# A change to a kernel

A Trainium2 kernel in Tile. Each change is traced through the code before it is run; then its result is given, and at the end why.

## The inputs

From the reference program:

~~~python
D_MODEL = 2048
BATCH = 1
SEQ = 512
DEPTH = 2
DEC_BATCH = 8
DEC_SEQ = 8
PAST_LEN = 2048
PAGE_SIZE = 128
HEAD_DIM = 128
MEM_HEADS = 4
MEM_WIDTH = MEM_HEADS * HEAD_DIM
N_MEM = 256
MIX_WIDTH = D_MODEL - MEM_WIDTH
N_A_LAYERS = DEPTH // 2
N_B_LAYERS = DEPTH - N_A_LAYERS
CONV_CH = MIX_WIDTH
CONV_WIDTH = 31
B_GROUPS = ((128, 1), (512, 4), (2048, 16))
N_GROUPS = len(B_GROUPS)
B_HEADS_PER_GROUP = MIX_WIDTH // (N_GROUPS * HEAD_DIM)
B_HEADS = N_GROUPS * B_HEADS_PER_GROUP
B_OUT = B_HEADS_PER_GROUP * HEAD_DIM
REL_BUCKETS = 32
REL_MAX_DIST = max(w for w, _ in B_GROUPS)
Q_BLOCK = 128
LN_EPS = 1e-5
ALPHA = (2 * DEPTH) ** 0.25
BETA = (8 * DEPTH) ** -0.25
NEG_INF = -1e30
A_IN_WIDTH = 3 * CONV_CH + 2 * MEM_WIDTH
B_IN_WIDTH = B_HEADS * HEAD_DIM + B_OUT + 2 * MEM_WIDTH
kernel_name = 'yoco_conformer_dilated_attn_decoder_step'
_drawn_inputs = setup_inputs
def setup_inputs(seed: int = 0) -> dict:
    key = jax.random.key(seed)
    ks = iter(jax.random.split(key, 32))
    f32 = jnp.float32
    def nrm(shape, scale):
        return jax.random.normal(next(ks), shape, f32) * scale
    kv_scale = jnp.array([1.0, BETA], f32)
    inp = {}
    inp['x_prompt'] = nrm((BATCH, SEQ, D_MODEL), 1.0)
    inp['x_sample'] = nrm((DEC_BATCH, DEC_SEQ, D_MODEL), 1.0)
    inp['state_conv'] = nrm((N_A_LAYERS, DEC_BATCH, CONV_WIDTH - 1, CONV_CH), 0.5)
    for g, (w, _) in enumerate(B_GROUPS):
        inp['state_kv_g%d' % g] = nrm((DEC_BATCH, min(w, PAST_LEN), 2, B_HEADS_PER_GROUP, HEAD_DIM), 1.0) * kv_scale[None, None, :, None, None]
    inp['cache_mem_kv'] = nrm((DEPTH, DEC_BATCH, N_MEM, 2, MEM_HEADS, HEAD_DIM), 1.0) * kv_scale[None, None, None, :, None, None]
    inp['mem_prompt'] = nrm((BATCH, N_MEM, D_MODEL), 1.0)
    inp['a_w_in'] = nrm((N_A_LAYERS, D_MODEL, A_IN_WIDTH), D_MODEL ** -0.5)
    inp['a_w_dw'] = nrm((N_A_LAYERS, CONV_WIDTH, CONV_CH), CONV_WIDTH ** -0.5)
    inp['a_b_dw'] = nrm((N_A_LAYERS, CONV_CH), 0.01)
    inp['a_cn_g'] = 1.0 + nrm((N_A_LAYERS, CONV_CH), 0.01)
    inp['a_cn_b'] = nrm((N_A_LAYERS, CONV_CH), 0.01)
    inp['a_w_out'] = nrm((N_A_LAYERS, CONV_CH + MEM_WIDTH, D_MODEL), (CONV_CH + MEM_WIDTH) ** -0.5 * BETA)
    inp['b_w_in'] = nrm((N_B_LAYERS, D_MODEL, B_IN_WIDTH), D_MODEL ** -0.5)
    inp['b_w_out'] = nrm((N_B_LAYERS, B_OUT + MEM_WIDTH, D_MODEL), (B_OUT + MEM_WIDTH) ** -0.5 * BETA)
    inp['w_kv_shared'] = (nrm((D_MODEL, 2, B_HEADS * HEAD_DIM), D_MODEL ** -0.5) * kv_scale[None, :, None]).reshape(D_MODEL, 2 * B_HEADS * HEAD_DIM)
    inp['w_mem_kv'] = (nrm((DEPTH, D_MODEL, 2, MEM_WIDTH), D_MODEL ** -0.5) * kv_scale[None, None, :, None]).reshape(DEPTH, D_MODEL, 2 * MEM_WIDTH)
    inp['rel_bias'] = nrm((REL_BUCKETS, B_HEADS), 0.5)
    inp['ln_g'] = 1.0 + nrm((DEPTH, D_MODEL), 0.01)
    inp['ln_b'] = nrm((DEPTH, D_MODEL), 0.01)
    return inp
def setup_inputs(seed=0):
    import zlib
    import numpy as np
    out = dict(_drawn_inputs(seed))
    spreads = {}
    factors = {'cache_mem_kv': 5.265,
     'a_b_dw': 8.0,
     'a_cn_g': 8.0,
     'a_cn_b': 8.0,
     'b_w_in': 4.0,
     'b_w_out': 3.917,
     'rel_bias': 8.0,
     'ln_g': 3.924,
     'ln_b': 3.993}
    for name, (base, spread) in spreads.items():
        noise = np.random.default_rng([zlib.crc32(name.encode()), seed]).standard_normal(out[name].shape)
        drawn = base * np.exp(spread * noise) if base else spread * noise
        out[name] = jnp.asarray(drawn.astype(out[name].dtype))
    for name, factor in factors.items():
        out[name] = (out[name] * factor).astype(out[name].dtype)
    return out
~~~

## The kernel

This version passes the check below. Parts that the changes do not touch are left out, as marked.

~~~python
import math
from collections import deque
from contextlib import ExitStack
import numpy as np
import concourse.bass as bass
import concourse.tile as tile
from concourse import mybir
from concourse._compat import with_exitstack
F32 = mybir.dt.float32
F32R = mybir.dt.float32r
AF = mybir.ActivationFunctionType
OP = mybir.AluOpType
AX = mybir.AxisListType
D = 2048
KT = 16
TP, TS = 512, 64
T = TP + TS
NMEM = 256
HD = 128
CH = 1536
# ... lines 21 to 26 stand in the diff
EPS = 1e-5
SCALE = HD ** -0.5
NEG = -1e30
LOWEST = -3.0e38
W0 = 384
W1 = 256 + 136 + 16
# ... lines 33 to 40 left out
def _onehots():
# ... lines 42 to 51 left out
    near = np.where((z >= 0) & (z % 4 == 0), z // 4, -1)
    g1n = vec(near, 4)
    far = np.where(((127 - y) >= 0) & ((127 - y) % 4 == 0), (127 - y) // 4, -1)
    g2 = vec(far, 16)
    g2s = vec(128 - np.arange(128), 16)
    g2n = vec(np.where(z == 0, 0, -1), 16)
# ... lines 58 to 64 stand in the diff
    U = ctx.enter_context(tc.tile_pool(name="upool", bufs=67))
    wpool = ctx.enter_context(tc.tile_pool(name="wpool", bufs=1))
    spool = ctx.enter_context(tc.tile_pool(name="spool", bufs=24))
    psum = ctx.enter_context(tc.tile_pool(name="psum", bufs=1, space=bass.MemoryType.PSUM))
    names = [0]
    def u(shape, dt=F32, name="u"):
        names[0] += 1
        return U.tile(list(shape), dt, tag="u", name=f"{name}{names[0]}")
    def small(n, name="s"):
        names[0] += 1
        return spool.tile([128, n], F32, tag="s", padded_shape=[128, 8], name=f"{name}{names[0]}")
    def at(shape=(128, 512)):
        names[0] += 1
        return psum.tile(list(shape), F32, tag="at", bufs=4, name=f"at{names[0]}")
    def cast(ap):
        return ap.bitcast(F32)
    consts = cpool.tile([128, 128 + 12 * 31 + 3 * 12 + 4 * 16], F32, name="consts")
    ident = consts[:, 0:128]
    dw = consts[:, 128:500]
    b_dw, cn_g, cn_b = (consts[:, 500 + 12 * i:512 + 12 * i] for i in range(3))
    lng = [consts[:, 536 + 16 * i:552 + 16 * i] for i in range(2)]
    lnb = [consts[:, 568 + 16 * i:584 + 16 * i] for i in range(2)]
    ones = cpool.tile([128, 128], F32, name="ones")
    nc.gpsimd.memset(ones, 1.0)
    eps = cpool.tile([128, 1], F32, name="eps")
    nc.gpsimd.memset(eps, EPS)
    qe = [cpool.tile([128, 512], F32, name=f"qe{i}") for i in range(3)]
    pe = [cpool.tile([128, 512], F32, name=f"pe{i}") for i in range(2)]
    for t_ in qe + pe:
        nc.gpsimd.memset(t_, 0.0)
    def diag(t_, lo=0, n=4):
        return bass.AP(tensor=t_.tensor, offset=t_.offset + lo * 128,
                       ap=[list(t_.ap[0]), [128, n], [40, 4], [1, 8]])
# ... lines 98 to 109 stand in the diff
    def add_quarters(*uns):
        hid = {}
        for un in uns:
            un.qi = {}
        for q in range(uns[0].nk // 4):
            for un in uns:
                if q % 2 == 0:
                    halves.append((un, q // 2))
                    hid[un] = len(halves) - 1
                un.qi[q] = len(quarters)
                quarters.append((un, q, hid[un]))
    def add_unit(*uns):
        add_quarters(*uns)
        n = uns[0].nk // 4
# ... lines 124 to 132 stand in the diff
            for un in (ua, ub):
                for q in range(n):
                    steps.append((un, q, [c], q == n - 1 and c == 1))
    def issue_dma(upto):
        while state["dma"] < min(upto, len(halves)):
# ... lines 138 to 144 stand in the diff
                continue
            if "s" in scopes and i % 3:
                r = scopes["s"][1].tile([128, 1024], F32, tag="raws", bufs=4, name=f"raw{i}")
            else:
                r = wpool.tile([128, 1024], F32, tag="raw", bufs=2, name=f"raw{i}")
            for o in (0, 512) if i < 2 else ():
                nc.sync.dma_start(r[:, o:o + 512], un.slab[:, o:o + 512])
                if i == o == 0:
                    ld_x(0)
            if i >= 2:
                nc.sync.dma_start(r, un.slab[:, h * 1024:(h + 1) * 1024])
            raws[i] = [r[:, 0:512], r[:, 512:1024]]
            state["dma"] += 1
    def issue_hi(upto):
        while state["hi"] < min(upto, len(quarters)):
            i = state["hi"]
            un, q, hidx = quarters[i]
# ... lines 162 to 169 stand in the diff
                lo = None
            nc.scalar.copy(hi, r)
            splits[i] = (hi, lo, r)
            state["hi"] += 1
    def issue_split(upto):
        while state["split"] < min(upto, len(quarters)):
            i = state["split"]
            issue_hi(i + 1)
            hi, lo, r = splits[i]
            if lo is None:
                lo = wpool.tile([128, 512], F32R, tag="wl", bufs=4, name=f"wl{i}")
# ... lines 181 to 185 left out
        for ln in lanes:
# ... lines 187 to 191 left out
    def one_bg():
        it = bg.popleft()
        while len(it) > 2 and not it[2]():
            stage_lanes()
        c, f = it[:2]
        f()
        state["avail"] -= c
    def drain(lane=None):
        for ln in (lanes if lane is None else [lanes[lane]]):
            while ln:
                for _ in ln.popleft():
                    pass
    def run_steps(upto=None):
        upto = len(steps) if upto is None else upto
        while state["pos"] < upto:
            i = state["pos"]
            un, q, cs, last = steps[i]
            if not hasattr(un, "ps"):
                names[0] += 1
                un.ps = psum.tile([128, 2, 512], F32, tag="pp", bufs=2, name=f"pp{names[0]}")
            qi = un.qi[q]
            issue_split(qi + 1)
            issue_dma(quarters[qi][2] + (6 if "s" in scopes else 4 if un.spare else 2))
            hi, lo = splits[qi]
            for kk in range(4):
                k = q * 4 + kk
                if un.ready:
                    for c in cs:
                        un.ready(k, c)
                w = (hi[:, kk * 128:(kk + 1) * 128], lo[:, kk * 128:(kk + 1) * 128])
                for a, (wi, xs) in enumerate(((0, un.hi), (0, un.lo), (1, un.hi))):
# ... lines 223 to 229 stand in the diff
            top = max(v.qi[w_] for v, w_, _, _ in steps[i:i + 4]) + 1
            issue_hi(top)
# ... lines 232 to 239 stand in the diff
    def finish_evac():
        un = steps[state["pos"] - 1][0]
        if un.evac:
            un.evac(un.ps)
            un.evac = None
            state["avail"] -= un.cost
    C576 = [(0, 288), (288, 288)]
    CPS = [(0, 256), (256, 320)]
    def cols(ps, n=288):
        return ps[:, :, 0:n]
    def two(t_, n=288):
        return t_.rearrange("p (c n) -> p c n", c=2)
    chunk_list = []
    cstate = dict(load=0, use=0, limit=8)
    ctiles = {}
    kvp = [None]
    def open_kv():
        scopes["kv"] = ExitStack()
        kvp[0] = scopes["kv"].enter_context(tc.tile_pool(name="kvpool", bufs=2))
    def open_extra(first=True):
# ... lines 260 to 262 left out
        kvp[0] = scopes["x"].enter_context(tc.tile_pool(name="xpool", bufs=7))
    def close_extra():
        scopes["x"].close()
# ... lines 266 to 269 left out
    def chunk_load():
        while cstate["load"] < min(cstate["use"] + 2, cstate["limit"]):
            i = cstate["load"]
            src = chunk_list[i]
            names[0] += 1
            t_ = kvp[0].tile([128, 2048], F32, tag="kv", bufs=2, name=f"kv{i}")
            nc.gpsimd.dma_start(t_, src)
            ctiles[i] = t_
            cstate["load"] += 1
# ... lines 279 to 281 left out
        t_ = ctiles.pop(i)
# ... lines 283 to 285 left out
        for p_ in range(2):
            for c in range(4):
                chunk_list.append(mc[l_, p_, c])
    for p_ in range(2):
        for c in list(range(1, 13)) + [0] + list(range(13, 26)):
            chunk_list.append(kc[p_, c])
    copies = [(o_rest[i], rest[i]) for i in range(32)] + [(o_kc[p_, c], kc[p_, c]) for p_ in range(2) for c in range(26)]
    copies = [(d[s:s + 64], t_[s:s + 64]) for d, t_ in copies for s in (0, 64)]
    def copy_some():
        if copies:
            nc.sync.dma_start(*copies.pop(0))
    def extra(shape, dt, name):
        names[0] += 1
        return kvp[0].tile(list(shape), dt, tag="x", name=f"{name}{names[0]}")
    def split_f32r(src, shape, name, other=False):
        hi = (extra if other else u)(shape, F32R, name + "h")
        lo = (extra if other else u)(shape, F32R, name + "l")
        nc.scalar.copy(hi, src)
        nc.vector.tensor_tensor(lo, src, cast(hi), op=OP.subtract)
        state["avail"] -= 0.67
        return hi, lo
    def load_mem():
        his, los = [], []
        raw = []
# ... lines 310 to 324 left out
    def mem_kv_units(l, his, los, kt, vt, spill=None):
        def evac(e):
            def f(ps):
                h = e % 4
                if e < 4 and spill is None:
                    if h % 2 == 0:
                        t_ = u([128, 2, NMEM], name="mk")
                        kt[h], kt[h + 1] = t_[:, 0, :], t_[:, 1, :]
                    t_ = kt[h]
                else:
                    t_ = u([128, NMEM], name="mkv")
                nc.scalar.copy(t_, ps[:, 0, :NMEM])
                nc.scalar.dma_start(o_mem[l, e], t_)
                if spill is not None:
                    nc.scalar.dma_start(spill[e], t_)
                elif e >= 4:
                    if h % 2 == 0:
                        v = u([128, 2, 2, HD], name="mv")
                        vt[h], vt[h + 1] = v[:, 0], v[:, 1]
                    def tr():
                        values(t_, vt[h])
                        yield
                    lanes[0].append(tr())
# ... lines 348 to 354 stand in the diff
        for c in range(2):
            p = at()
            nc.tensor.matmul(p[:, :288], ones, s[:, c * 288:(c + 1) * 288], start=True, stop=True)
            ps.append(p)
        return ps
    def mem_prompt(q, kt, vt, h, sink):
        for half in range(2):
            lg = at()
# ... lines 363 to 365 left out
            nm, sm, rs = small(2), small(2), small(2)
            nc.vector.reduce_max(nm, lg.rearrange("p (a n) -> p a n", a=2), axis=AX.X, negate=True)
            P = u([128, 512], name="mp")
            for a in range(2):
                nc.scalar.activation(P[:, a * 256:(a + 1) * 256], lg[:, a * 256:(a + 1) * 256], AF.Exp,
                                     bias=nm[:, a:a + 1], accum_out=sm[:, a:a + 1])
# ... lines 372 to 388 left out
            sink(h, half * 256, 256, o[:, 0:256])
            yield 0.35
    def rows_out(acc, rs, sink, pair):
        ob = u([128, 128], name="ob")
        nc.vector.tensor_scalar(ob, acc[:, 0:128], rs, None, op0=OP.mult)
        yield
        p = at()
        nc.tensor.transpose(p[:, 0:128], ob, ident)
# ... lines 397 to 406 stand in the diff
            for b2 in range(2):
                b = c * 2 + b2
                for g in range(4):
                    nc.tensor.matmul(lg[32 * g:32 * g + 32, 0:256], Q[:, g * 128 + b * 32:g * 128 + b * 32 + 32],
                                     ck[:, g, b2, :], start=(b == 0), stop=(b == 3), tile_position=(0, 32 * g))
            yield
        nm, sm, rs = small(1), small(1), small(1)
        nc.vector.reduce_max(nm, lg[:, 0:256], axis=AX.X, negate=True)
# ... lines 415 to 448 left out
        for _ in range(6):
# ... lines 450 to 454 left out
        for p_ in range(2):
# ... lines 456 to 514 left out
        def f(ps):
            sg[j] = u([128, T], name="sg")
            nc.scalar.activation(sg[j][:, 0:TP].rearrange("p (c n) -> p c n", c=2), cols(ps, 256), AF.Sigmoid)
            nc.scalar.activation(sg[j][:, TP:T], ps[:, 1, 256:320], AF.Sigmoid)
        return f
    def ev_ga(j):
        def f(ps):
# ... lines 522 to 574 left out
            def shift():
                ps_ = colsum(cv)
                cst_["shift"] = u([128, T], name="shift")
                for c in range(2):
                    nc.vector.tensor_scalar(cst_["shift"][:, c * 288:(c + 1) * 288], ps_[c][:, :288], 1.0 / 128, None,
                                            op0=OP.mult)
                yield 0.75
            def shifted():
                nc.vector.tensor_tensor(cv, cv, cst_["shift"], op=OP.subtract)
# ... lines 584 to 588 left out
                    nc.vector.tensor_copy(cst_["s1"], cv)
                    cst_["s2"] = cst_.pop("sq")
                else:
                    nc.vector.tensor_tensor(cst_["s1"], cst_["s1"], cv, op=OP.add)
            def square2():
                nc.vector.tensor_tensor(cst_["s2"], cst_["s2"], cst_.pop("sq"), op=OP.add)
# ... lines 595 to 605 left out
    cath, catl = {}, {}
    def ev_qm(h):
        def f(ps):
            t_ = qm[h] = u([128, T], name="qm")
            nc.scalar.activation(two(t_), cols(ps), AF.Copy, scale=SCALE)
        return f
    def ev_gate(dst, h):
        def f(ps):
            t_ = dst[h] = u([128, T], name="gt")
            nc.scalar.activation(two(t_), cols(ps), AF.Silu)
        return f
    def m_sink(gates, outs, base):
        def f(h, t0, n, src):
            if outs[h] is None:
                outs[h] = u([128, T], name="mo")
            nc.vector.tensor_tensor(outs[h][:, t0:t0 + n], src, gates[h][:, t0:t0 + n], op=OP.mult)
        return f
    def every(n, gen):
        for _ in gen:
            for _ in range(n):
                yield
    def mem_tasks(q, kt, vt, gates, outs, base):
        sink = m_sink(gates, outs, base)
# ... lines 629 to 637 stand in the diff
        for h in range(len(outs)):
            cath[base + h], catl[base + h] = split_f32r(outs[h], [128, T], "cat")
            outs[h] = None
    hooks.setdefault(20, []).append(lambda: lanes[2].append(bias_task()))
    GA, GB, GT, QM, GM = 0, 12, 24, 36, 40
    order = ORDER.split()
    count = dict(qm=0, gm=0, gt=0, p=0)
    seq = []
    for it in order:
# ... lines 647 to 651 left out
        if it in count:
            count[it] += 1
    gt = [None] * NCT
    for it in seq:
# ... lines 656 to 659 left out
        if kind == "mk":
# ... lines 661 to 663 left out
            continue
        row, ev, ch = {"gb": (GB, ev_gb, CPS), "ga": (GA, ev_ga, CPS), "qm": (QM, ev_qm, C576),
                       "gm": (GM, lambda h: ev_gate(gm, h), C576), "gt": (GT, lambda h: ev_gate(gt, h), C576)}[kind]
        un = Unit(wa[row + j], KT, xh, xl, ch, ev(j), x_ready, cost=0.75 if kind == "ga" else 0.0)
        if j or kind not in ("gb", "ga"):
            add_unit(un)
        elif kind == "gb":
            first_ = un
        else:
# ... lines 673 to 697 stand in the diff
            st[key] = [at()[:, 0:288] for _ in range(2)]
            spread(src, st[key])
    def conv_stats():
        yield from rstd_of(cst_, CH)
        for key in ("mean", "rstd"):
            t_ = u([128, T], name="stat")
            for c in range(2):
                nc.scalar.copy(t_[:, c * 288:(c + 1) * 288], cst_[key][c])
            cst_[key] = t_
        cst_["ok"] = True
        yield 0.0
    def conv_out(j):
        z = convs[j]
        def norm():
            nc.vector.tensor_tensor(z, z, cst_["mean"], op=OP.subtract)
            nc.vector.tensor_tensor(z, z, cst_["rstd"], op=OP.mult)
            nc.scalar.activation(z, z, AF.Silu, bias=cn_b[:, j:j + 1], scale=cn_g[:, j:j + 1])
        def gate():
            nc.vector.tensor_tensor(z, z, gt[j], op=OP.mult)
            f_ = extra if j in (6, 7, 8) else u
            cath[j] = f_([128, T], F32R, "cath")
            nc.scalar.copy(cath[j], z)
        def low():
            f_ = extra if j in (6, 7, 8) else u
# ... lines 722 to 734 left out
    rr = [None] * KT
    ln = {}
    def ev_out(e, xhs, xls, key):
        st = ln.setdefault(key, {})
        def f(ps):
            r = rr[e] = u([128, T], name="r")
            nc.vector.scalar_tensor_tensor(two(r), two(cast(xhs[e])), ALPHA, cols(ps), op0=OP.mult, op1=OP.add)
            nc.vector.scalar_tensor_tensor(r, cast(xls[e]), ALPHA, r, op0=OP.mult, op1=OP.add)
            if e == 0:
                ps_ = colsum(r)
                st["shift"] = u([128, T], name="shift")
                for c in range(2):
                    nc.vector.tensor_scalar(st["shift"][:, c * 288:(c + 1) * 288], ps_[c][:, :288], 1.0 / 128, None,
                                            op0=OP.mult)
            nc.vector.tensor_tensor(r, r, st["shift"], op=OP.subtract)
            sq = u([128, T], name="sq")
            nc.scalar.activation(sq, r, AF.Square)
            if e == 0:
                st["s1"] = u([128, T], name="s1")
# ... lines 754 to 761 stand in the diff
        for _ in range(3):
            yield 0.0
# ... lines 764 to 819 stand in the diff
        nc.vector.tensor_tensor(r, r, st["mean"][c], op=OP.subtract)
        nc.vector.tensor_tensor(r, r, st["rstd"][c], op=OP.mult)
        nc.scalar.activation(r, r, AF.Identity, bias=lnb[0][:, e:e + 1], scale=lng[0][:, e:e + 1])
        return r
    klist = [12, 13, 14, 15] + list(range(12))
    class Late:
        def __init__(self, d, order):
            self.d, self.order = d, order
        def __getitem__(self, k):
            return self.d[self.order[k]]
    def cat_ready(k, c):
        while klist[k] not in catl:
# ... lines 832 to 835 left out
    for un in out_a[2:]:
# ... lines 837 to 843 left out
    spill = tc.dram_tile([8, 128, NMEM], F32, name="spill")
# ... lines 845 to 863 left out
    n_fill = len(steps)
    yh, yl = [None] * KT, [None] * KT
# ... lines 866 to 891 left out
        pr, h2 = divmod(h, 2)
        def f(ps):
            if pr not in qn:
                qn[pr] = u([128, 3, 2, TS], name="qn")
            t_ = q_[g, h] = u([128, TP], name="q")
            for r in range(4):
                nc.scalar.activation(cls_view(t_)[:, r], ps_cls(ps)[:, r], AF.Copy, scale=SCALE)
            nc.vector.tensor_scalar(qn[pr][:, g, h2, :], ps[:, 1, 256:320], SCALE, None, op0=OP.mult)
        return f
    def ev_kv(kind, g, h):
        pr, h2 = divmod(h, 2)
        def f(ps):
            new = kn if kind == 0 else vn
            if pr not in new:
                new[pr] = u([128, 2, 3, TS], name="new")
            t_ = u([128, TP], name="kv")
            if g == 0:
                nc.scalar.copy(t_.rearrange("p (c n) -> p c n", c=2), cols(ps, 256))
            else:
                for r in range(4):
                    nc.scalar.copy(cls_view(t_)[:, r], ps_cls(ps)[:, r])
            nc.vector.tensor_copy(new[pr][:, h2, g, :], ps[:, 1, 256:320])
            nc.gpsimd.dma_start(o_kv[kind, g, h], t_)
            if kind == 0:
                k_[g, h] = t_
            else:
                def tr():
                    yield
                    p = at()
                    for b in range(4):
                        nc.tensor.transpose(p[:, b * 128:(b + 1) * 128], t_[:, b * 128:(b + 1) * 128], ident)
                    v = v_[g, h] = u([128, 4, HD], name="vt")
                    nc.scalar.copy(v, p.rearrange("p (b d) -> p b d", b=4))
                    yield
                lanes[2].append(tr())
        return f
    def prompt_attn(h):
        bias = {}
# ... lines 930 to 997 left out
        for i, (c0, n) in enumerate(((0, 320), (320, 512), (832, 512), (1344, 512))):
# ... lines 999 to 1034 left out
        nm, sm, rs = small(1), small(4), small(1)
# ... lines 1036 to 1069 left out
        pv = at()
        nvt = u([128, 512], name="nvt")
        for h2 in range(2):
# ... lines 1073 to 1095 left out
        while not (h in pdone and h // 2 in sdone):
# ... lines 1097 to 1099 left out
        cath[h], catl[h] = split_f32r(oo[h], [128, T], "cat")
        oo[h] = gtb[h] = None
        yield 0.7
    def chain(f, *tasks):
        def g(ps):
            f(ps)
            for lane, t_ in tasks:
                lanes[lane].append(t_)
        return g
# ... lines 1109 to 1113 left out
        def f(ps):
            t_ = qmb[h] = u([128, T], name="qmb")
            nc.scalar.activation(two(t_), cols(ps), AF.Copy, scale=SCALE)
# ... lines 1117 to 1120 left out
    def unit_b(row, ev, ch=CPS):
# ... lines 1122 to 1127 left out
    for pr in range(2):
        hs = (2 * pr, 2 * pr + 1)
        for h in hs:
            for g in range(3):
                ev = ev_q(g, h)
                if h % 2 and g == 2:
                    ev = chain(ev, (1, every(2, sample_keys(pr))))
                add_unit(unit_b(B_Q + g * 4 + h, ev))
        for h in hs:
            for g in range(3):
                ev = ev_kv(0, g, h)
                if h % 2 and g == 2:
                    ev = chain(ev, (1, every(2 - pr, sample_rest(pr))))
                add_unit(unit_b(B_K + g * 4 + h, ev))
        for h in hs:
            for g in range(3):
                ev = ev_kv(1, g, h)
                if g == 2:
                    ev = chain(ev, (0, prompt_attn(h)))
                    if h % 2:
                        ev = chain(ev, (2, mark(pr)))
                add_unit(unit_b(B_V + g * 4 + h, ev))
    for h in range(4):
        add_unit(unit_b(B_GT + h, chain(ev_gate(gtb, h), (2, gate_o(h))), C576))
    n_b = len(steps)
    order_b = [4, 5, 6, 7, 0, 1, 2, 3]
# ... lines 1154 to 1164 stand in the diff
        scopes["s"] = (es_, es_.enter_context(tc.tile_pool(name="spool2", bufs=4)))
    def root_table():
        nc.scalar.activation(small(1), eps, AF.Sqrt)
    for i in (n_gate + 24, n_b + 8):
        hooks.setdefault(i, []).append(root_table)
# ... lines 1170 to 1175 stand in the diff
    for k in range(4, KT):
        hooks.setdefault((k - 4) // 4 * 2 + 1, []).append(lambda k=k: x_ready(k, None))
    temp_pool()
    issue_dma(1)
    for k in range(KT):
        if k:
            ld_x(k)
        if k % 4 == 3:
            issue_dma(k // 4 + 2)
# ... lines 1185 to 1197 left out
    drain()
# ... lines 1199 to 1214 left out
    for c in range(2):
        for e in range(KT):
# ... lines 1217 to 1219 left out
            if len(behind) > 2:
                bg.append(behind.popleft())
    bg.extend(behind)
    state["extra"] = 0.3
    run_steps(n_fill + 16)
    while bg:
        one_bg()
    state["extra"] = 0.0
    ln.pop("a")
    reopen_kv()
# ... lines 1230 to 1242 stand in the diff
    a = {k: np.asarray(v) for k, v in inputs.items()}
    f4 = np.float32
    def slabs(w):
        k, e = w.shape
        return np.ascontiguousarray(w.reshape(k // 128, 128, e // 128, 128).transpose(2, 1, 0, 3)).reshape(
            e // 128, 128, k)
    x = np.concatenate([a["x_prompt"].reshape(TP, D), a["x_sample"].reshape(TS, D)], 0)
    xt = np.ascontiguousarray(x.reshape(T, KT, 128).transpose(2, 1, 0))
    memt = np.ascontiguousarray(a["mem_prompt"].reshape(NMEM, KT, 128).transpose(2, 1, 0))
# ... lines 1252 to 1256 left out
    wbo = a["b_w_out"][0]
    wbo = slabs(np.concatenate([wbo[512:], wbo[:512]], 0))
# ... lines 1259 to 1281 left out
    rest = np.ascontiguousarray(a["state_kv_g2"].reshape(8, 128, 16, 1024)[:, :, 8:]).reshape(32, 128, 2048)
    mc = np.empty((2, 2, 4, 128, 2048), f4)
    for l in range(2):
        m = split_heads(a["cache_mem_kv"][l])
        mk = m[:, 0].reshape(2, 2, 2, 2, 2, NMEM, HD)
        mc[l, :, 0:2] = mk.transpose(0, 3, 6, 1, 2, 4, 5).reshape(2, 2, 128, 2048)
        mv = m[:, 1].reshape(2, 2, 2, 4, 2, 128, HD)
        mc[l, :, 2:4] = mv.transpose(0, 4, 5, 1, 2, 3, 6).reshape(2, 2, 128, 2048)
# ... lines 1290 to 1296 stand in the diff
    for k, v in ins.items():
        args[k] = nc.dram_tensor(k, v.shape, mybir.dt.from_np(v.dtype), kind="ExternalInput").ap()
    for k, s in outs.items():
        args[k] = nc.dram_tensor(k, s, F32, kind="ExternalOutput").ap()
# ... lines 1301 to 1307 stand in the diff
    g_p = []
    for g in range(3):
        t = kvp[:, g]
        if g:
            t = t.reshape(2, 4, 128, 4, 128).transpose(0, 1, 2, 4, 3).reshape(2, 4, 128, TP)
        t = t.transpose(3, 0, 1, 2)
        g_p.append(np.ascontiguousarray(t[TP - min((128, 512, 2048)[g], TP):])[None])
    new = r["o_kvn"].reshape(2, 2, 128, 2, 3, 8, 8).transpose(4, 5, 6, 0, 1, 3, 2).reshape(3, 8, 8, 2, 4, HD)
# ... lines 1316 to 1322 left out
    s1 = np.empty((2, 2, 2, 2, 4, 128, 4, HD), f4)
    s1[:, 0] = ok[:, 1:5].reshape(2, 4, 128, 2, 2, 4, 128).transpose(0, 3, 4, 1, 6, 5, 2)
    s1[:, 1] = ok[:, 14:18].reshape(2, 4, 128, 2, 2, 4, HD).transpose(0, 3, 4, 5, 2, 1, 6)
    s2 = np.empty((2, 2, 2, 2, 4, 128, 8, HD), f4)
# ... lines 1327 to 1330 left out
    full = np.empty((8, 128, 16, 2, 4, HD), f4)
# ... lines 1332 to 1338 left out
~~~

## The check

Each version is built for the chip and then run in the instruction-level simulator with its race detector on. The run must end, and the outputs must be finite and agree with the reference within bounds. A version can fail by a data race, a semaphore race, a deadlock, NaN or inf, wrong values, a read of memory that it has not written, or a refusal by the build. The simulator fills memory that was never written with NaN and refuses most reads of bytes that still belong to an earlier tile. Tile gives a tile its slot at its first write; tiles of one tag take their slots in the order in which the code first writes them, while other ready work may be reordered; a deadlock over slots is found when the kernel is built. The race detector takes semaphore waits and drains, with what follows from them, as order. Queue order serves between TensorE's matmuls and transposes, except in the row-tile case below; on another engine it does not order a compute instruction's write after an earlier compute instruction's read, whatever the distance. It also counts as data races, when nothing orders them, two engines on one PSUM bank and 32-partition quadrant, reads included; two matmuls from different row tiles of one tiling mode into one bank and quadrant; and two Pool instructions in which different Q7 cores both read or both write the same 16 partitions, the cores being counted from each operand's start partition. A wait on an engine's compute instruction covers its earlier compute instructions. Most reads of SBUF or PSUM bytes last written under another tensor's name are refused, padding included.

## Change 1, to the kernel above

~~~diff
--- before.py
+++ after.py
@@ -21,6 +21,8 @@
 ORDER = "p p qm mk p qm p qm p qm p gm gm gm gm mem p p p gt p p p"
 N_EARLY = ORDER.split().count("gt")
 NCT = CH // 128
+FIRST, N_SPLIT, N_CENTRE = 256, 9, 12
+ON_DVE = (3, 7, 11, 13)
 TAPS = 31
 HIST = TAPS - 1
 ALPHA = 4 ** 0.25
@@ -58,7 +60,7 @@
     return np.concatenate([g0, g1, g1s, g1n, g2, g2s, g2n], 1)
 @with_exitstack
 def trunk(ctx, tc, xt, memt, wm, wa, wao, wb, wbo, cst, scv, kc, rest, mc, relb, oneh,
-          o_y, o_cp, o_cs, o_kv, o_kvn, o_kc, o_rest, o_mem):
+          o_y, o_yf, o_cp, o_cs, o_kv, o_kvn, o_kc, o_rest, o_mem):
     nc = tc.nc
     ctx.enter_context(tc.manual_schedule())
     cpool = ctx.enter_context(tc.tile_pool(name="cpool", bufs=1))
@@ -98,12 +100,12 @@
     scopes = {}
     class Unit:
         def __init__(self, slab, nk, hi, lo, chunks, evac, ready=None, keep=False, cost=0.3):
-            self.spare = False
+            self.spare, self.tail = None, None
             self.slab, self.nk, self.hi, self.lo = slab, nk, hi, lo
             self.chunks, self.evac, self.ready, self.keep, self.cost = chunks, evac, ready, keep, cost
     steps, quarters, halves = [], [], []
     raws, splits = {}, {}
-    state = dict(dma=0, hi=0, split=0, pos=0, avail=0.0, extra=0.0)
+    state = dict(dma=0, hi=0, split=0, pos=0, avail=0.0, extra=0.0, cap=4.0)
     lanes = [deque(), deque(), deque()]
     bg = deque()
     hooks = {}
@@ -124,9 +126,12 @@
         for q in range(n):
             for un in uns:
                 steps.append((un, q, range(len(un.chunks)), q == n - 1))
+    def keep_first(*a):
+        state["keep"] = state.get("keep", 0) + 1
+        return (extra if state["keep"] <= 4 else u)(*a)
     def add_two(ua, ub):
         for un in (ua, ub):
-            un.keep = True
+            un.keep = keep_first
             add_quarters(un)
         n = ua.nk // 4
         for c in range(2):
@@ -138,7 +143,7 @@
             i = state["dma"]
             un, h = halves[i]
             if un.spare and i % 2:
-                raws[i] = [extra([128, 512], F32, "rawx") for _ in range(2)]
+                raws[i] = [un.spare([128, 512], F32, "rawx") for _ in range(2)]
                 for o in range(2):
                     nc.sync.dma_start(raws[i][o], un.slab[:, h * 1024 + o * 512:h * 1024 + o * 512 + 512])
                 state["dma"] += 1
@@ -162,8 +167,7 @@
             issue_dma(hidx + 1)
             r = raws[hidx][q % 2]
             if un.keep:
-                state["keep"] = state.get("keep", 0) + 1
-                f_ = extra if state["keep"] <= 2 else u
+                f_ = un.keep
                 hi, lo = f_([128, 512], F32R, "keep"), f_([128, 512], F32R, "keep")
             else:
                 hi = wpool.tile([128, 512], F32R, tag="wh", bufs=5, name=f"wh{i}")
@@ -223,7 +227,10 @@
                     for c in cs:
                         c0, n = un.chunks[c]
                         nc.tensor.matmul(un.ps[:, c, :n], w[wi], xs[k][:, c0:c0 + n],
-                                         start=(k == 0 and a == 0), stop=(k == un.nk - 1 and a == 2))
+                                         start=(k == 0 and a == 0),
+                                         stop=(k == un.nk - 1 and a == 2 and not un.tail))
+            if last and un.tail:
+                un.tail(un.ps)
             state["avail"] += sum(un.chunks[c][1] for c in cs) * 12 / 2400 + state["extra"]
             for f in hooks.pop(i, []):
                 f()
@@ -232,8 +239,10 @@
             issue_split(max(v.qi[w_] for v, w_, _, _ in steps[i:i + 3]) + 1)
             if i and steps[i - 1][3]:
                 finish_evac()
+            if cstate["use"]:
+                chunk_load()
             stage_lanes()
-            state["avail"] = min(state["avail"], 4.0)
+            state["avail"] = min(state["avail"], state["cap"])
             while bg and state["avail"] > 0 and (len(bg[0]) < 3 or bg[0][2]()):
                 one_bg()
             state["pos"] += 1
@@ -348,7 +357,7 @@
             return f
         us = [Unit(wm[l, e], KT, his, los, [(0, NMEM)], evac(e)) for e in range(8)]
         for un in us:
-            un.spare = spill is not None
+            un.spare = extra if spill is not None else None
             add_unit(un)
     def colsum(s):
         ps = []
@@ -397,10 +406,8 @@
         for h2 in range(2):
             sink(pair * 2 + h2, TP, TS, p[:, h2 * 64:(h2 + 1) * 64])
         yield
-    def mem_sample(qs, pair, sink):
+    def mem_sample(pair, sink):
         Q = qe[pair]
-        for h2 in range(2):
-            nc.vector.tensor_copy(diag(Q, h2 * 2, 2), qs[h2].rearrange("p (a b s) -> p a b s", a=2, b=4))
         lg = at()
         for c in range(2):
             ck = chunk_next().rearrange("p (g b n) -> p g b n", g=4, b=2)
@@ -629,9 +636,12 @@
         def t1():
             for h in range(4):
                 yield from mem_prompt(q[h], kt[h], vt[h], h, sink)
+        for h in range(4):
+            nc.vector.tensor_copy(diag(qe[h // 2], h % 2 * 2, 2),
+                                  q[h][:, TP:T].rearrange("p (a b s) -> p a b s", a=2, b=4))
         def t2():
             for p_ in range(2):
-                yield from mem_sample([q[p_ * 2 + i][:, TP:T] for i in range(2)], p_, sink)
+                yield from mem_sample(p_, sink)
         lanes[0].append(t1())
         lanes[1].append(every(2, t2()))
     def cat_split(outs, base):
@@ -673,25 +683,27 @@
             add_unit(first_, un)
         if kind == "ga" and j == NCT - 1:
             n_seq = len(steps)
-    def col_sums(t_, p, o):
-        for c in range(6):
-            nc.tensor.matmul(p[0:96, o + c:o + c + 1], t_[:, c * 96:(c + 1) * 96], ones[:, 0:1], start=True, stop=True)
-    def spread(src, dst):
-        for c in range(6):
-            nc.tensor.matmul(dst[c // 3][:, (c % 3) * 96:(c % 3) * 96 + 96],
-                             src[0:96, c:c + 1].to_broadcast([96, 128]), ident[0:96, 0:96], start=True, stop=True)
-    def deviation(p, n):
-        m, v = small(6), small(6)
-        nc.vector.tensor_scalar(m[0:96, 0:6], p[0:96, 0:6], 1.0 / n, None, op0=OP.mult)
-        nc.vector.tensor_tensor(v[0:96, 0:6], m[0:96, 0:6], m[0:96, 0:6], op=OP.mult)
-        nc.vector.scalar_tensor_tensor(v[0:96, 0:6], p[0:96, 6:12], 1.0 / n, v[0:96, 0:6], op0=OP.mult, op1=OP.subtract)
-        nc.scalar.activation(v[0:96, 0:6], v[0:96, 0:6], AF.Sqrt, bias=eps[0:96], scale=1.0)
-        nc.vector.reciprocal(v[0:96, 0:6], v[0:96, 0:6])
+    def col_sums(ts, p, o, w=96, c0=0, n=6):
+        for c in range(n):
+            for i, t_ in enumerate(ts):
+                nc.tensor.matmul(p[0:w, o + c:o + c + 1], t_[:, c0 + c * w:c0 + (c + 1) * w], ones[:, 0:1],
+                                 start=(i == 0), stop=(i == len(ts) - 1))
+    def spread(src, dst, w=96, per=3):
+        for c in range(len(dst) * per):
+            nc.tensor.matmul(dst[c // per][:, (c % per) * w:(c % per) * w + w],
+                             src[0:w, c:c + 1].to_broadcast([w, 128]), ident[0:w, 0:w], start=True, stop=True)
+    def deviation(p, n, w=96, k=6):
+        m, v = small(6)[0:w, 0:k], small(6)[0:w, 0:k]
+        nc.vector.tensor_scalar(m, p[0:w, 0:k], 1.0 / n, None, op0=OP.mult)
+        nc.vector.tensor_tensor(v, m, m, op=OP.mult)
+        nc.vector.scalar_tensor_tensor(v, p[0:w, 6:6 + k], 1.0 / n, v, op0=OP.mult, op1=OP.subtract)
+        nc.scalar.activation(v, v, AF.Sqrt, bias=eps[0:w], scale=1.0)
+        nc.vector.reciprocal(v, v)
         return m, v
     def rstd_of(st, n):
         p = at()
-        col_sums(st.pop("s1"), p, 0)
-        col_sums(st.pop("s2"), p, 6)
+        col_sums([st.pop("s1")], p, 0)
+        col_sums([st.pop("s2")], p, 6)
         m, v = deviation(p, n)
         yield 0.8
         for key, src in (("mean", m), ("rstd", v)):
@@ -754,8 +766,7 @@
                 nc.vector.tensor_copy(st["s1"], r)
                 st["s2"] = sq
             else:
-                if key == "a" or e < KT - 1:
-                    nc.vector.tensor_tensor(st["s1"], st["s1"], r, op=OP.add)
+                nc.vector.tensor_tensor(st["s1"], st["s1"], r, op=OP.add)
                 nc.vector.tensor_tensor(st["s2"], st["s2"], sq, op=OP.add)
         return f
     def ln_stats():
@@ -764,56 +775,6 @@
         yield from rstd_of(ln["a"], D)
         ln["a"]["ok"] = True
         yield 0.0
-    def last_norm():
-        st = ln["b"]
-        halves = [slice(c * 288, (c + 1) * 288) for c in range(2)]
-        scaled = u([128, 128], name="scaled")
-        nc.scalar.activation(scaled, ones, AF.Copy, scale=-1.0 / D)
-        nm, rstd = u([128, T], name="mean"), u([128, T], name="var")
-        ps = []
-        p = at()
-        for s in halves:
-            ps.append(at()[:, 0:288])
-            nc.tensor.matmul(ps[-1], scaled, st["s1"][:, s], start=True, stop=False)
-            nc.tensor.matmul(ps[-1], scaled, rr[KT - 1][:, s], start=False, stop=True)
-        for c, s in enumerate(halves):
-            nc.scalar.copy(nm[:, s], ps[c])
-        nc.vector.tensor_tensor(st["s1"], st["s1"], rr[KT - 1], op=OP.add)
-        col_sums(st["s2"], p, 6)
-        col_sums(st["s1"], p, 0)
-        centred = {}
-        def centre(e):
-            nc.vector.tensor_tensor(rr[e], rr[e], nm, op=OP.add)
-            centred[e] = [rr[e]]
-        def centre_pe(e, t_):
-            for c, s in enumerate(halves):
-                nc.tensor.matmul(t_[c], ident, rr[e][:, s], start=True, stop=False)
-                nc.tensor.matmul(t_[c], ones[0:1, :], nm[0:1, s], start=False, stop=True)
-            centred[e] = t_
-        def pair():
-            t_ = psum.tile([128, 2, 512], F32, tag="pp", bufs=2, name="ppc")
-            return [t_[:, c, 0:288] for c in range(2)]
-        for e in range(3):
-            centre(e)
-        m, v = deviation(p, D)
-        for e in range(3, 8):
-            centre(e)
-        spread(v, ps)
-        centre_pe(8, pair())
-        for c, s in enumerate(halves):
-            nc.scalar.copy(rstd[:, s], ps[c])
-        centre_pe(9, pair())
-        for e in range(KT):
-            r = rr[e]
-            if e not in centred:
-                centre(e)
-            if len(centred[e]) == 1:
-                nc.vector.tensor_tensor(r, r, rstd, op=OP.mult)
-            else:
-                for c, s in enumerate(halves):
-                    nc.vector.tensor_tensor(r[:, s], centred[e][c], rstd[:, s], op=OP.mult)
-            nc.scalar.activation(r, r, AF.Identity, bias=lnb[1][:, e:e + 1], scale=lng[1][:, e:e + 1])
-            nc.sync.dma_start(o_y[e], r)
     def ln_apply(e, c):
         st = ln["a"]
         r = rr[e][:, c * 288:(c + 1) * 288]
@@ -1154,11 +1115,178 @@
     def o_ready(k, c):
         while order_b[k] not in catl:
             stage_lanes()
-    out_b = [Unit(wbo[e], 8, Late(cath, order_b), Late(catl, order_b), C576, ev_out(e, yh, yl, "b"), o_ready, cost=3.3)
-             for e in range(KT)]
+    fin = {}
+    def residual(e):
+        rr[e] = u([128, T], name="r")
+        nc.vector.tensor_tensor(rr[e], cast(yh[e]), cast(yl[e]), op=OP.add)
+        yh[e] = yl[e] = None
+    def ev_last(e, c0, n, full):
+        s_ = slice(c0, c0 + n)
+        def f(ps):
+            if full or c0:
+                residual(e)
+            r = rr[e][:, s_]
+            if full:
+                nc.vector.scalar_tensor_tensor(two(r), two(r), ALPHA, cols(ps), op0=OP.mult, op1=OP.add)
+            else:
+                nc.vector.scalar_tensor_tensor(r, r, ALPHA, ps[:, 0, 0:n], op0=OP.mult, op1=OP.add)
+            if e == 0:
+                ps_ = colsum(r)
+                fin["shift"] = u([128, T], F32R, name="shift")
+                for c in range(2):
+                    nc.vector.tensor_scalar(fin["shift"][:, c * 288:(c + 1) * 288], ps_[c][:, :288], -1.0 / 128, None,
+                                            op0=OP.mult)
+            if full:
+                nc.vector.tensor_tensor(r, r, cast(fin["shift"])[:, s_], op=OP.add)
+            sq = fin["sq"] = u([128, n], name="sq")
+            nc.scalar.activation(sq, r, AF.Square)
+            parts = [(0, slice(0, FIRST)), (1, slice(FIRST, T))] if full else [(1 if c0 else 0, slice(0, n))]
+            for i, part in parts if e < KT - 1 or c0 else ():
+                for key, t_ in (("s1", r), ("s2", sq)):
+                    if e:
+                        nc.vector.tensor_tensor(fin[key, i], fin[key, i], t_[:, part], op=OP.add)
+                    else:
+                        fin[key, i] = {"s1": qe, "s2": pe}[key][i][:, 0:part.stop - part.start]
+                        nc.vector.tensor_copy(fin[key, i], t_[:, part])
+        return f
+    def shift_in(c0, n):
+        def f(ps):
+            nc.tensor.matmul(ps[:, 0, 0:n], fin["one"], fin["shift"][0:1, c0:c0 + n], start=False, stop=True)
+        return f
+    def last_consts():
+        fin["one"], fin["scaled"] = u([1, 128], F32R, name="one"), qe[2][:, 0:128]
+        nc.scalar.copy(fin["one"], ones[0:1, :])
+        nc.scalar.activation(fin["scaled"], ones, AF.Copy, scale=-1.0 / D)
+    def centre(e, s_):
+        r = rr[e][:, s_]
+        nc.vector.tensor_tensor(r, r, fin["nm", s_.start], op=OP.add)
+    def finish(e, s_, src=None):
+        r = rr[e][:, s_]
+        nc.vector.tensor_tensor(r, r if src is None else src, fin["rstd", s_.start], op=OP.mult)
+        return r
+    def affine(e, s_):
+        r = rr[e][:, s_]
+        if s_.start:
+            nc.scalar.activation(r, r, AF.Identity, bias=lnb[1][:, e:e + 1], scale=lng[1][:, e:e + 1])
+            nc.sync.dma_start(o_y[e], r)
+            return
+        if e % 2 == 0:
+            fin["out"] = u([128, 2, FIRST], name="out")
+        if e in ON_DVE:
+            nc.vector.tensor_scalar(fin["out"][:, e % 2, :], r, lng[1][:, e:e + 1], lnb[1][:, e:e + 1], op0=OP.mult,
+                                    op1=OP.add)
+        else:
+            nc.scalar.activation(fin["out"][:, e % 2, :], r, AF.Identity, bias=lnb[1][:, e:e + 1],
+                                 scale=lng[1][:, e:e + 1])
+        if e % 2:
+            nc.sync.dma_start(o_yf[e // 2], fin["out"])
+    def last_stats(s_, n, tiles, between):
+        i = s_.start
+        nm, rstd = u([128, n], name="mean"), u([128, n], name="var")
+        fin["nm", i], fin["rstd", i] = nm, rstd
+        k = next(k for k in range(1, n) if n % k == 0 and n // k <= 128)
+        w = n // k
+        p, pm = at(), at()[:, 0:n]
+        def sums(o, t_, first, stop):
+            for c in range(k):
+                nc.tensor.matmul(p[0:w, o + c:o + c + 1], t_[:, c * w:(c + 1) * w], ones[:, 0:1],
+                                 start=(first and c == 0), stop=(stop and c == k - 1), skip_group_check=True)
+        def means(t_, **flags):
+            nc.tensor.matmul(pm, fin["scaled"], t_, **flags)
+        done = not tiles
+        sums(0, fin["s1", 1 if i else 0], True, False)
+        sums(6, fin["s2", 1 if i else 0], False, done)
+        means(fin["s1", 1 if i else 0], start=True, stop=done)
+        for e in tiles:
+            means(rr[e][:, s_], start=False, stop=True)
+            sums(0, rr[e][:, s_], False, False)
+            sums(6, fin["sq"], False, True)
+        nc.scalar.copy(nm, pm)
+        between()
+        m, v = deviation(p, D, w, k)
+        yield
+        pv = at()
+        spread(v, [pv], w, k)
+        nc.scalar.copy(rstd, pv[:, 0:n])
+    def first_tokens():
+        s_ = slice(FIRST, T)
+        yield 0.0
+        for _ in last_stats(s_, T - FIRST, [], lambda: None):
+            yield 0.4
+        for e in range(KT + 1):
+            if e < KT:
+                bg.append((0.4, lambda e=e: centre(e, s_)))
+                bg.append((0.4, lambda e=e: finish(e, s_)))
+            if e:
+                bg.append((0.0, lambda e=e: affine(e - 1, s_)))
+    def last_tokens():
+        s_ = slice(0, FIRST)
+        own = KT - N_CENTRE
+        nmh, nml = u([1, FIRST], F32R, name="nmh"), u([1, FIRST], F32R, name="nml")
+        late = []
+        def between():
+            nm = fin["nm", 0]
+            nc.scalar.copy(nmh, nm[0:1])
+            while bg:
+                it_ = bg.popleft()
+                it_[1]() if it_[0] else late.append(it_[1])
+            nc.vector.tensor_tensor(nml, nm[0:1], cast(nmh), op=OP.subtract)
+        it = last_stats(s_, FIRST, [KT - 1], between)
+        next(it)
+        for e in range(own):
+            centre(e, s_)
+        where = []
+        for i in range(2):
+            t_ = psum.tile([128, 2, 512], F32, tag="pp", bufs=2, name="ppc")
+            where += [t_[:, c, o:o + FIRST] for c in range(2) for o in (0, FIRST)]
+        def centre_pe(i):
+            t_ = where[i]
+            nc.tensor.matmul(t_, ident, rr[own + i][:, s_], start=True, stop=False)
+            nc.tensor.matmul(t_, fin["one"], nmh, start=False, stop=False)
+            nc.tensor.matmul(t_, fin["one"], nml, start=False, stop=True)
+        for i in range(2):
+            centre_pe(i)
+        for _ in it:
+            pass
+        for f in late:
+            f()
+        for i in range(2, N_CENTRE):
+            if i == len(where):
+                t_ = at()
+                where += [t_[:, o:o + FIRST] for o in (0, FIRST)]
+            centre_pe(i)
+        for e in range(KT):
+            if e < own:
+                finish(e, s_)
+            else:
+                finish(e, s_, where[e - own])
+            affine(e, s_)
+    def unit_last(e, ch, ev, cost):
+        return Unit(wbo[e], 8, Late(cath, order_b), Late(catl, order_b), ch, ev, o_ready, cost=cost)
+    def kept(e):
+        if e >= KT - 2:
+            return None
+        return extra if e >= KT - 4 else u
+    out_b = [unit_last(e, C576, ev_last(e, 0, T, True), 3.3) for e in range(KT - N_SPLIT)]
     add_unit(*out_b[:2])
     for un in out_b[2:]:
         add_unit(un)
+    again = []
+    for e in range(KT - N_SPLIT, KT):
+        ev = ev_last(e, FIRST, T - FIRST, False)
+        if e == KT - 1:
+            ev = chain(ev, (0, first_tokens()))
+        un = unit_last(e, [(FIRST, T - FIRST)], ev, 1.9)
+        un.keep, un.spare = kept(e), u
+        un.tail = shift_in(FIRST, T - FIRST)
+        add_unit(un)
+        un2 = unit_last(e, [(0, FIRST)], ev_last(e, 0, FIRST, False), 1.6)
+        un2.qi = un.qi
+        un2.tail = shift_in(0, FIRST)
+        again.append(un2)
+    for un in again:
+        for q in range(2):
+            steps.append((un, q, range(1), q == 1))
     n_end = len(steps)
     def temp_pool():
         es_ = ExitStack()
@@ -1170,6 +1298,8 @@
     for i in range(16, n_out):
         if i % 3 and not n_mk - 14 <= i < n_memkv:
             hooks.setdefault(i, []).append(copy_some)
+    for i in range(n_fill + 60, n_b - 20, 5):
+        hooks.setdefault(i, []).append(copy_some)
     for j in range(8):
         hooks.setdefault(n_mk - 14 + j, []).append(lambda j=j: ld_mem(j))
         hooks.setdefault(n_mk - 10 + j, []).append(lambda j=j: sp_mem(j))
@@ -1230,13 +1360,20 @@
     chunk_load()
     run_steps(n_b - 8)
     cat_split(mob, 4)
+    run_steps(n_b)
+    drain(1)
+    scopes["kv"].close()
+    scopes["x"] = ExitStack()
+    kvp[0] = scopes["x"].enter_context(tc.tile_pool(name="kpool", bufs=8))
+    last_consts()
+    run_steps(n_end - 2 * N_SPLIT)
+    state["extra"], state["cap"] = 0.3, 1.2
     run_steps(n_end)
-    while copies:
-        copy_some()
+    assert not copies
     drain()
     finish_evac()
-    last_norm()
-    scopes["kv"].close()
+    last_tokens()
+    close_extra()
 def kernel(**inputs):
     import concourse.bacc as _bacc
     from concourse.bass_utils import run_bass_kernel_spmd as _run
@@ -1290,7 +1427,7 @@
     ins = dict(xt=xt, memt=memt, wm=wm, wa=wa, wao=wao, wb=wb, wbo=wbo, cst=cst, scv=scv, kc=kc, rest=rest, mc=mc,
                relb=a["rel_bias"], oneh=_onehots())
     ins = {k: np.ascontiguousarray(v) for k, v in ins.items()}
-    outs = dict(o_y=(KT, 128, T), o_cp=(128, NCT, HIST), o_cs=(NCT, 128, 8, HIST + 8), o_kv=(2, 3, 4, 128, TP),
+    outs = dict(o_y=(KT, 128, T - FIRST), o_yf=(KT // 2, 128, 2, FIRST), o_cp=(128, NCT, HIST), o_cs=(NCT, 128, 8, HIST + 8), o_kv=(2, 3, 4, 128, TP),
                 o_kvn=(2, 2, 128, 384), o_kc=kc.shape, o_rest=rest.shape, o_mem=(2, 8, 128, NMEM))
     nc = _bacc.Bacc("TRN2", target_bir_lowering=False, num_devices=1)
     args = {}
@@ -1301,7 +1438,8 @@
     with tile.TileContext(nc) as tc:
         trunk(tc, **args)
     r = _run(nc, [ins], core_ids=[0]).results[0]
-    y = r["o_y"].transpose(2, 0, 1).reshape(T, D)
+    y = np.concatenate([r["o_yf"].transpose(3, 0, 2, 1).reshape(FIRST, D),
+                        r["o_y"].transpose(2, 0, 1).reshape(T - FIRST, D)], 0)
     cp = r["o_cp"].transpose(2, 1, 0).reshape(1, 1, HIST, CH)
     cs = r["o_cs"][..., 8:].transpose(2, 3, 0, 1).reshape(1, 8, HIST, CH)
     kvp = r["o_kv"]
~~~

### Trace

1. Hunks in order.
   - Constants `FIRST=256, N_SPLIT=9, N_CENTRE=12, ON_DVE`; new argument `o_yf`.
   - `Unit` gains `tail`; `spare` becomes an allocator; `state` gains `cap`.
   - `keep_first` and `un.keep` choose tag "x" or "u"; spare raws come from `un.spare`.
   - `run_steps`: `stop` depends on `tail`, the tail call, an added `chunk_load()`, and `cap`.
   - `mem_sample` loses its `diag(Q)` copies; `mem_tasks` does them eagerly in `qe`.
   - `col_sums`, `spread` and `deviation` take widths.
   - `last_norm` goes; `ev_last`, `last_stats`, `first_tokens`, `last_tokens` arrive and use `qe`, `pe`, tags "u", "at" and "pp".
   - `out_b` is split for e = 7..15, with nine `again` units.
   - Copy hooks are added; `kpool` (8 tiles) replaces kvpool at `n_b`; outputs are `o_y` (16,128,320) and `o_yf` (8,128,2,256).

2. `keep_first`. Formerly two quarters used `extra` for hi and lo, four tiles. Now `state["keep"] <= 4` counts calls, again four tiles. Same allocation.

3. Tail. The last main matmul has `stop` false, then `shift_in` adds `fin["one"]` (1x128) times `shift[0:1, c0:c0+n]`, `start=False`, both F32R. The first unit with a tail is e=7; `fin["shift"]` is written in the evacuation of e=0, and `fin["one"]` in `last_consts` at `n_b`. The sign is -1/128, and the full path adds the same rounded value. `colsum` makes all rows equal, so row 0 is representative. Columns and sign agree.

4. Weights reused by `again`. `un2.qi = un.qi`, and `splits[qi]` is never popped in the printed lines. e=7..11 hold 5x4 = 20 "u" tiles; e=12,13 hold 8 "x" tiles, equal to `bufs=8`. e=14,15 need four `wh` and four `wl` tiles, against 5 and 4 slots. No later quarter asks for one, so these four stay.

5. Does "u" (67 slots) run out? The tightest point is the evacuation of e=9, in the step of unit 10, q0, taking the largest lookahead of 6 halves. yh/yl: 14. rr: 9+1. cath/catl: 16. shift and one: 2. Kept hi through unit 11: 10; lo through 11 q0: 9. Spare raws of alternate halves: 2+2 and one unread piece: 5. Total 66. After `residual`, two y tiles are dead, so `sq` brings it to 65. At e=10: 12+11+16+2+20+4 = 65. At e=15: 16 rr, 16 cat, 20 kept, 2, plus sq and statistics, below 60. It fits, narrowly, with no other long-lived "u" tile visible.

6. Residual and second halves. For e>=7, the 256.. part comes first and calls `residual` since `c0` is nonzero; the 0..256 part finds `rr[e]` present. The reads of yh and yl precede their release. `again` units have their own `ps`, because `hasattr(un,"ps")` is false on the new objects.

7. Sums. At e=0, `fin["s1", i]` and `fin["s2", i]` become views of `qe[i]` and `pe[i]`, 256 and 320 columns within 512. `scaled` is in `qe[2]`, so they are disjoint. Are those buffers still in use by sample tasks? `drain(1)` at `n_b` runs lane 1 dry first. At e=15 with c0=0 the adds are skipped; `last_stats` receives `[KT - 1]` and adds `rr[15]` and `fin["sq"]`, which is that evacuation's square because `finish_evac()` precedes `last_tokens()`. Each part is counted once.

8. `last_stats` flags. n=256 gives k=2, w=128; n=320 gives k=4, w=80. Only the first column has `start=True`. On the Trainium skill's PSUM page it clears the bits over the whole bank for the written quadrants, and later columns without it overwrite where the bit is clear. Columns 0..k-1 and 6..6+k-1 are disjoint, and w is constant, so the quadrants match. The later additions then accumulate. `pm` is another tile and therefore another bank. Numerically sound.

9. `deviation` returns [w,k] views; `spread(v,[pv],w,k)` writes k*w = n columns. The old path gives 96 and 6 with lists in `rstd_of`. Shapes agree.

10. `last_tokens`. `pp` gives two tiles, eight regions of 256; i=8 and i=10 each take an `at` tile, making 12. Regions pair up in one 2 KiB bank, and `start=True` of the second clears bits of the first. Does that spoil the first? Its three matmuls are already issued in TensorE order, and the same page says bits are cleared, not data. `p`, `pm` and `pv` are read before the four-slot tag wraps. DVE reads against PE writes in a bank are ordered by Tile's same-bank tracking.

11. `between` empties `bg`: centre and finish (cost 0.4) run, affine (0.0) goes to `late` in order, after each tile's finish. `nm`, `nmh` and `nml` are written before `centre_pe`, whose path reads row 0 only. `first_tokens` has filled `bg` by `drain()`. `fin["out"]` is fully written for even then odd e before its DMA. DMA of r[:,256:] and writes of r[:,0:256] touch different bytes.

12. Eager `diag` into `qe`. In layer a, "qm" units precede "mem", so `q[h]` exists. In layer b the caller is in left-out lines. Could an earlier queued sample task overwrite `qe`? Lane 1 is FIFO; only an earlier `sample_keys` would matter, and the printed additions of those come after the left-out unit block. Not decidable further.

13. `chunk_load()` between steps asks for chunk use+1 earlier. With two slots the load waits only for reads already traced, if the chunk in use is fully traced at a yield. The printed part of `mem_sample` finishes its matmuls before `yield`; other consumers and `chunk_next` are left out. Loads stop at `limit`, and lane 1 is dry before the pool closes.

14. `kpool` is 8x2 KiB = 16 KiB, in place of kvpool's 2x8 KiB. Calls to `extra` for e=12,13 come well after `n_b`. The `assert not copies` count (168) depends on hidden step totals, with further hooks added.

15. Output assembly: `o_yf` transpose(3,0,2,1) gives token, pair, parity, partition, i.e. the e*128+p order; the `o_y` part follows with 320 tokens. The layout matches.

16. Nothing printed leads to a failure. The riskiest points are the "u" occupancy of 66 of 67 and the early `chunk_load()`. The riskiest new access is the bank-sharing `centre_pe` group, closed by each group's sequential `start=True ... stop=True`. A slot deadlock would be the first alternative. The forecast is a pass.

Verdict before the run: it passes the check (chance of passing: 71 in 100).

### Result

The version passed the check.

## Why change 1 passed

A near version deadlocked:

~~~text
DeadlockException: Deadlock detected!
Tile keep1131_19091 (needed by I-19092, InstTensorCopy from kernel.py::185) is waiting for a slot of tag 'u' of pool 'upool' (bufs=67); all of that tag's slots are held by cath1065_18193, cath1072_18245, cath1074_18249, cath1076_18253, cath1078_18257, cath1084_18342, cath1088_18466, cath1094_18599, catl1066_18194, catl1073_18246, catl1075_18250, catl1077_18254, catl1079_18258, catl1085_18343, catl1089_18467, catl1095_18600, fin1090_18532, keep1107_18877, keep1108_18878, keep1109_18881, keep1111_18910, keep1112_18945, keep1113_18946, keep1114_18949, keep1116_18965, keep1117_18989, keep1118_1899 [cut]
[cut]
~~~

From that version to this one (the hunks that bear on the fault; 8 others are left out):

~~~diff
--- before.py
+++ after.py
@@ -22,6 +22,6 @@
 N_EARLY = ORDER.split().count("gt")
 NCT = CH // 128
-FIRST, N_SPLIT, N_AHEAD, N_CENTRE, N_BETWEEN = 256, 10, 2, 12, 4
-ON_DVE = (9, 11, 13)
+FIRST, N_SPLIT, N_CENTRE = 256, 9, 12
+ON_DVE = (3, 7, 11, 13)
 TAPS = 31
 HIST = TAPS - 1
@@ -1127,14 +1117,18 @@
             stage_lanes()
     fin = {}
+    def residual(e):
+        rr[e] = u([128, T], name="r")
+        nc.vector.tensor_tensor(rr[e], cast(yh[e]), cast(yl[e]), op=OP.add)
+        yh[e] = yl[e] = None
     def ev_last(e, c0, n, full):
         s_ = slice(c0, c0 + n)
         def f(ps):
-            r, rest_ = cast(yh[e])[:, s_], cast(yl[e])[:, s_]
+            if full or c0:
+                residual(e)
+            r = rr[e][:, s_]
             if full:
                 nc.vector.scalar_tensor_tensor(two(r), two(r), ALPHA, cols(ps), op0=OP.mult, op1=OP.add)
             else:
                 nc.vector.scalar_tensor_tensor(r, r, ALPHA, ps[:, 0, 0:n], op0=OP.mult, op1=OP.add)
-            if full or c0:
-                nc.vector.scalar_tensor_tensor(r, rest_, ALPHA, r, op0=OP.mult, op1=OP.add)
             if e == 0:
                 ps_ = colsum(r)
@@ -1145,35 +1139,32 @@
             if full:
                 nc.vector.tensor_tensor(r, r, cast(fin["shift"])[:, s_], op=OP.add)
-            nc.scalar.activation(rest_, r, AF.Square)
+            sq = fin["sq"] = u([128, n], name="sq")
+            nc.scalar.activation(sq, r, AF.Square)
             parts = [(0, slice(0, FIRST)), (1, slice(FIRST, T))] if full else [(1 if c0 else 0, slice(0, n))]
             for i, part in parts if e < KT - 1 or c0 else ():
-                for key, t_ in (("s1", r), ("s2", rest_)):
+                for key, t_ in (("s1", r), ("s2", sq)):
                     if e:
                         nc.vector.tensor_tensor(fin[key, i], fin[key, i], t_[:, part], op=OP.add)
                     else:
-                        fin[key, i] = u([128, part.stop - part.start], name=key)
+                        fin[key, i] = {"s1": qe, "s2": pe}[key][i][:, 0:part.stop - part.start]
                         nc.vector.tensor_copy(fin[key, i], t_[:, part])
         return f
-    def rest_in(e, c0, n):
+    def shift_in(c0, n):
         def f(ps):
-            if c0 == 0:
-                nc.tensor.matmul(ps[:, 0, 0:n], fin["alpha"], yl[e][:, c0:c0 + n], start=False, stop=False)
             nc.tensor.matmul(ps[:, 0, 0:n], fin["one"], fin["shift"][0:1, c0:c0 + n], start=False, stop=True)
         return f
     def last_consts():
-        t_ = u([128, 3, 128], F32R, name="fin")
-        fin["alpha"], fin["one"], fin["scaled"] = t_[:, 0], t_[0:1, 1], cast(t_[:, 2])
-        nc.scalar.activation(fin["alpha"], ident, AF.Copy, scale=ALPHA)
+        fin["one"], fin["scaled"] = u([1, 128], F32R, name="one"), qe[2][:, 0:128]
         nc.scalar.copy(fin["one"], ones[0:1, :])
         nc.scalar.activation(fin["scaled"], ones, AF.Copy, scale=-1.0 / D)
     def centre(e, s_):
-        r = cast(yh[e])[:, s_]
+        r = rr[e][:, s_]
         nc.vector.tensor_tensor(r, r, fin["nm", s_.start], op=OP.add)
     def finish(e, s_, src=None):
-        r = cast(yh[e])[:, s_]
+        r = rr[e][:, s_]
         nc.vector.tensor_tensor(r, r if src is None else src, fin["rstd", s_.start], op=OP.mult)
         return r
     def affine(e, s_):
-        r = cast(yh[e])[:, s_]
+        r = rr[e][:, s_]
         if s_.start:
             nc.scalar.activation(r, r, AF.Identity, bias=lnb[1][:, e:e + 1], scale=lng[1][:, e:e + 1])
@@ -1272,17 +1266,6 @@
     def kept(e):
         if e >= KT - 2:
-            names[0] += 1
-            return None, lambda: wpool.tile([128, 512], F32R, tag="wl", bufs=4, name=f"wl_{names[0]}")
-        if e == KT - 5:
-            free = []
-            def f_(*a):
-                if not free:
-                    names[0] += 1
-                    t_ = wpool.tile([128, 1024], F32R, tag="raw", bufs=2, name=f"keep{names[0]}")
-                    free.extend((t_[:, 0:512], t_[:, 512:1024]))
-                return free.pop(0)
-        else:
-            f_ = extra if e >= KT - 4 else u
-        return f_, lambda: f_([128, 512], F32R, "keep")
+            return None
+        return extra if e >= KT - 4 else u
     out_b = [unit_last(e, C576, ev_last(e, 0, T, True), 3.3) for e in range(KT - N_SPLIT)]
     add_unit(*out_b[:2])
@@ -1295,10 +1278,10 @@
             ev = chain(ev, (0, first_tokens()))
         un = unit_last(e, [(FIRST, T - FIRST)], ev, 1.9)
-        un.keep, un.lows = kept(e)
-        un.tail = rest_in(e, FIRST, T - FIRST)
+        un.keep, un.spare = kept(e), u
+        un.tail = shift_in(FIRST, T - FIRST)
         add_unit(un)
         un2 = unit_last(e, [(0, FIRST)], ev_last(e, 0, FIRST, False), 1.6)
-        un2.qi, un2.lows = un.qi, un.lows
-        un2.tail = rest_in(e, 0, FIRST)
+        un2.qi = un.qi
+        un2.tail = shift_in(0, FIRST)
         again.append(un2)
     for un in again:
~~~

The tightest resource is tag `u` of `upool`, `bufs=67`. The code sets that number, and the message shows that exceeding it stops the build.

The near version kept its result in `yh[e]` and squares in `yl[e]`. Its second-half tail also read `yl[e]` (`fin["alpha"], yl[e]`). With `N_SPLIT` 10, ten low tiles stayed live until the repeats.

Counted from the printed lines, the tiles due to be live together were:
- 16 `yh` and 10 `yl`
- 16 `cath`/`catl`
- 20 kept weights (e = 6..10), if each quarter holds a hi and a lo tile; the lines that use `un.lows` are left out
- 4 sums
- `fin` and `shift`

That is 68 against 67. The message agrees: `keep1131` waits, and the holders include eight `cath`, eight `catl`, `fin1090` and many `keep` tiles. The list is cut, so the exact total at the stop is likely rather than shown.

Here `residual` folds both halves into one `r`, and `yh[e] = yl[e] = None` follows. `sq` is temporary, and the sums live in `qe` and `pe`. Kept weights in `u` are still 20 (e = 7..11), now with raw halves from `un.spare`. With the largest lookahead of 6 halves, as step 5 takes it, the count at the evacuation of e=9 is at most 14+10+16+2+19+5 = 66, under the limit.

On a chip. No chip run of this version is shown, and a pass in the simulator leaves that open.

The trace in hindsight. The forecast was right. Step 5 decided it. Its counts recompute to 66, then 65 with `sq`, 65 at e=10 and 57 at e=15. Its 5 raw tiles assume the less favourable parity of halves; the other parity gives fewer. Step 5's "no other long-lived" tile, step 12 (layer b caller), step 13 (`chunk_next` and other consumers) and step 14 (the copy count) rested on left-out lines. The pass settles them for this build and simulator: slots suffice, early chunk loads do not lock, and `assert not copies` holds. Step 5 also names `residual` as the point after which the two y tiles are dead.

To carry over. When a change keeps weights for a second pass, add up every live tile of the shared tag at each evacuation, lookahead included. Also check whether the second pass still reads operands that the first pass would otherwise release.
